# A change to a kernel

A Trainium2 kernel in raw Bass. Each change is traced through the code before it is run; then its result is given, and at the end why.

## The inputs

From the reference program:

~~~python
D_MODEL = 2048
BATCH = 1
SEQ = 256
DEPTH = 2
CHUNK = 64
N_MIXERS = 2
N_A = (DEPTH + 1) // 2
N_B = DEPTH // 2
RMS_EPS = 1e-6
A_HEAD = 64
A_HEADS = D_MODEL // A_HEAD
A_DECAY_LORA = max(32, int(round(1.8 * D_MODEL ** 0.5 / 32)) * 32)
A_AAA_LORA = max(32, int(round(1.8 * D_MODEL ** 0.5 / 32)) * 32)
A_MV_LORA = max(32, int(round(1.3 * D_MODEL ** 0.5 / 32)) * 32)
A_GATE_LORA = max(32, int(round(0.6 * D_MODEL ** 0.8 / 32)) * 32)
A_GN_EPS = A_HEAD * 1e-5
B_HEADS = 16
B_HEAD_DIM = 128
B_KV_RANK = 512
B_IDX_HEADS = 8
B_IDX_DIM = 128
TOPK_MAX = 256
Q_BLOCK = 128
B_Q_W = B_HEADS * B_HEAD_DIM
B_QI_W = B_IDX_HEADS * B_IDX_DIM
B_IN_W = B_Q_W + B_KV_RANK + B_QI_W + B_IDX_DIM + B_IDX_HEADS
B_SCALE = B_HEAD_DIM ** -0.5
B_IDX_W_SCALE = (B_IDX_HEADS ** -0.5) * (B_IDX_DIM ** -0.5)
D_FF = ((8 * D_MODEL // 3 + 255) // 256) * 256
kernel_name = 'hybrid_rwkv7_dsa_adaln_encoder'
~~~

The reference program's inputs, by name, type and shape:

~~~text
x: float32 [1, 256, 2048]
c: float32 [1, 2048]
ada_w: float32 [2, 2048, 12288]
ada_b: float32 [2, 12288]
a_mu: float32 [1, 6, 2048]
a_w_rkv: float32 [1, 3, 2048, 2048]
a_w0: float32 [1, 2048]
a_w1: float32 [1, 2048, 96]
a_w2: float32 [1, 96, 2048]
a_a0: float32 [1, 2048]
a_a1: float32 [1, 2048, 96]
a_a2: float32 [1, 96, 2048]
a_v0: float32 [0, 2048]
a_v1: float32 [0, 2048, 64]
a_v2: float32 [0, 64, 2048]
a_g1: float32 [1, 2048, 256]
a_g2: float32 [1, 256, 2048]
a_k_k: float32 [1, 2048]
a_k_a: float32 [1, 2048]
a_r_k: float32 [1, 32, 64]
a_ln_w: float32 [1, 2048]
a_ln_b: float32 [1, 2048]
a_w_o: float32 [1, 2048, 2048]
b_w_in: float32 [1, 2048, 3720]
b_kv_norm: float32 [1, 512]
b_kidx_norm: float32 [1, 128]
b_w_uk: float32 [1, 16, 128, 512]
b_w_uv: float32 [1, 16, 512, 128]
b_w_o: float32 [1, 2048, 2048]
f_w1: float32 [2, 2048, 5632]
f_w3: float32 [2, 2048, 5632]
f_w2: float32 [2, 5632, 2048]
final_norm: float32 [2048]
~~~

## The kernel

This version passes the check below. Parts that the changes do not touch are left out, as marked.

~~~python
from contextlib import ExitStack
import concourse.bass as bass
from concourse import mybir
P = 128
T = 256
D = 2048
KT = D // P
FF = 5632
FT = FF // P
HD = 64
C = 64
NC = T // C
COLS = 256
UK = 4
UNIT = UK * COLS
RAW, SPL = 8, 4
# ... lines 17 to 45 left out
class Evac:
# ... lines 47 to 57 left out
    def small_out(self, act, i, g, used):
# ... lines 59 to 61 left out
        p.nc.scalar.activation(self.small[:, g], p.ps[:, 2 * g:2 * g + 2, T:2 * T], ACT.Copy).then_inc(p.s(f"small_out{g}"), 1)
# ... lines 63 to 87 left out
        at = 16 * self.scale + k
# ... lines 89 to 93 left out
        at = 16 * self.shift + k
# ... lines 95 to 98 left out
        at = 16 * self.shift + k
        p.nc.vector.scalar_tensor_tensor(p.act_lo[:, k, :], p.nt[:, k % 4, :], p.mod[:, at:at + 1],
                                         p.act_hi[:, k, :].bitcast(F32), ADD, SUB).then_inc(p.s("act_ready"), 1)
class Mixed:
# ... lines 103 to 113 left out
    def m1(self, act, k, c):
# ... lines 115 to 117 left out
        p.nc.scalar.activation(p.m1[:, c % 2:c % 2 + 1, :], p.hpad[:, bass.ds(k, 1), 1:T + 1], ACT.Copy,
# ... lines 119 to 124 left out
    def copy(self, act, k, c):
        p = self.p
        act.wait_ge(p.s("mixed"), k + (self.m0 + 1))
        p.nc.scalar.activation(self.hi[:, bass.ds(k, 1), :], p.mixf[:, c:c + 1, :], ACT.Copy).then_inc(p.s("act_hi"), 1)
# ... lines 129 to 136 left out
    def low(self, dve, k, c=None):
        p = self.p
        c = k % 4 if c is None else c
# ... lines 140 to 156 left out
class MixedWhole:
# ... lines 158 to 160 left out
    def act_one(self, act, mu, k, step, c):
        p = self.p
        act.wait_ge(p.s("mixed"), step + (self.m0 - 1))
        p.nc.scalar.activation(p.m1[:, c % 2:c % 2 + 1, :], p.hpad[:, bass.ds(k, 1), 1:T + 1], ACT.Copy,
# ... lines 165 to 182 left out
class ToScratch(Evac):
# ... lines 184 to 192 left out
    def pool(self, pool):
        p = self.p
        with pool.Fori(0, self.n) as i:
# ... lines 196 to 199 left out
class AddGated(Evac):
# ... lines 201 to 230 left out
    def scaled(self, act, m):
        p = self.p
        p.nc.scalar.activation(p.fin[:, bass.ds(m, 1), :], p.x[:, bass.ds(m, 1), :], ACT.Copy,
# ... lines 234 to 251 left out
    def last_act(self, act):
# ... lines 253 to 259 left out
        act.sem_inc(p.s("small_out1"), 1)
        act.sem_inc(p.s("group_taken1"), 1)
# ... lines 262 to 273 left out
class Glu(Evac):
# ... lines 275 to 278 left out
    def act(self, act, i, g, used):
# ... lines 280 to 285 left out
        else:
            act.wait_ge(s("hidden"), i + (self.c + 2))
            nc.scalar.activation(p.hid_hi[:, bass.ds(i * 2, 2), :], p.hf[:], ACT.Copy).then_inc(s("hid_hi"), 1)
# ... lines 289 to 307 left out
class ToProj(Evac):
# ... lines 309 to 314 left out
    def dve_end(self, dve):
# ... lines 316 to 319 left out
        dve.sem_inc(p.s("proj_done"), 1)
# ... lines 321 to 328 left out
class Linear:
# ... lines 330 to 342 left out
        self.stretches, at = [], 0
# ... lines 344 to 351 left out
    def over(self, eng, lo, hi, body):
        if hi - lo == 1:
            body(lo)
        elif hi > lo:
            with eng.Fori(lo, hi) as i:
# ... lines 357 to 361 left out
    def sync(self, sp):
# ... lines 363 to 365 left out
        def raw_pair(i, source, a, r):
            for u in range(RAW):
                if source is not None:
                    sp.wait_ge(s("unit_split"), i * 8 + (self.s0 + u + 1))
                    p.load_unit(sp, u, source(i, u))
                if a is not None and u % 4 == 1:
# ... lines 372 to 425 left out
        at = 1 if self.order or s0 == 0 else 0
# ... lines 427 to 437 left out
    def vector(self, dve):
# ... lines 439 to 457 left out
        for lo, hi, a in self.stretches:
            def body(i, tail=False):
                for u in range(4, 7):
                    p.split_lo(dve, i, u, s0, size)
                if a is not None:
# ... lines 463 to 465 left out
                if tail and evac.by_tile:
                    if a is not None:
# ... lines 468 to 476 left out
                for u in range(4):
                    if a is not None and u == 3:
# ... lines 479 to 486 left out
            def ordered():
# ... lines 488 to 490 left out
                if a is not None:
# ... lines 492 to 499 left out
                if a is not None:
# ... lines 501 to 512 left out
            if a is not None and (a + 2 * (hi - lo)) % 16 == 0:
# ... lines 514 to 547 left out
        at = 0
# ... lines 549 to 561 left out
class Loras:
# ... lines 563 to 610 left out
    def take(self, act, n):
# ... lines 612 to 615 left out
        if q == 2:
            nc.scalar.activation(self.out(q, t), o, ACT.Copy).then_inc(s("lora_taken"), 1)
# ... lines 618 to 622 left out
    def scalar(self, act):
# ... lines 624 to 631 left out
        nc.scalar.activation(p.lhid[0:96, 1, :], ps[0:96, 5, 0:T], ACT.Copy).then_inc(s("lora_taken"), 1)
# ... lines 633 to 645 left out
        at = slice(ADA_LORA, ADA_FIRST)
# ... lines 647 to 684 left out
    def tensor(self, pe):
        p, nc, s, ps = self.p, self.p.nc, self.p.s, self.p.ps
        for n, units, kt, cols, banks, done in self.inner:
# ... lines 688 to 702 left out
            pe.sem_inc(s("lora_in"), 1)
# ... lines 704 to 707 left out
class Entry:
# ... lines 709 to 813 left out
    def m1(self, act, q, k):
# ... lines 815 to 817 left out
        at = 16 * self.inputs[q][0] + k
        p.nc.scalar.activation(p.m1[:, n % 2, :], p.hpad[:, k, 1:T + 1], ACT.Copy, scale=p.omu[:, at:at + 1]).then_inc(p.s("mix_m1"), 1)
# ... lines 820 to 824 left out
        to = p.mixf[:, k % 4, :] if q else self.inputs[0][1][:, k, :]
        at = PV_MU + 16 * self.inputs[q][0] + k
        p.nc.vector.scalar_tensor_tensor(to, p.hpad[:, k, 0:T], p.pv[:, at:at + 1], p.m1[:, n % 2, :], MUL,
                                         ADD).then_inc(p.s("mixed"), 1)
    def high(self, act, k):
        p = self.p
        act.wait_ge(p.s("mixed"), self.nth(1, k) + 1)
        p.nc.scalar.activation(self.inputs[1][1][:, k, 0, :], p.mixf[:, k % 4, :], ACT.Copy).then_inc(p.s("act_hi"), 1)
# ... lines 833 to 843 left out
    def scalar(self, act):
# ... lines 845 to 866 left out
        nc.scalar.activation(p.ada_ring[:, 0, 0:2 * 512], p.ps[:, 0:2, :].rearrange("p b t -> p (b t)"), ACT.Copy).then_inc(s("group_taken0"), 1)
        act.sem_inc(s("small_out0"), 1)
        act.sem_inc(s("small_out1"), 1)
        act.wait_ge(s("first_used"), 2 * KT)
        nc.scalar.activation(p.ada_ring[:, 1, 0:2 * 512], p.ps[:, 4:6, :].rearrange("p b t -> p (b t)"), ACT.Copy).then_inc(s("rest_taken"), 1)
    def vector(self, dve):
# ... lines 873 to 920 left out
        dve.sem_inc(s("ada_loaded0"), 16 * KT)
        dve.sem_inc(s("ada_loaded1"), 16 * KT)
# ... lines 923 to 926 left out
    def tensor(self, pe):
# ... lines 928 to 947 left out
        with pe.Fori(1, KT // 4) as i:
# ... lines 949 to 951 left out
class Attention:
# ... lines 953 to 958 left out
    def __init__(self, prog, following):
# ... lines 960 to 965 left out
        self.taken = prog.cgs_of_proj
# ... lines 967 to 976 left out
    def pool(self, pool):
        pool.sem_inc(self.p.s("cleared"), 1)
# ... lines 979 to 982 left out
    def sync(self, sp):
# ... lines 984 to 988 left out
        def more(n):
# ... lines 990 to 996 left out
        for n in range(self.early):
            more(n)
        for k in range(HEADS):
# ... lines 1000 to 1002 left out
            for h, what in self.plan[k]:
                if what:
                    more(h)
# ... lines 1006 to 1013 left out
    def take_expanded(self, act, h):
        p, s = self.p, self.p.s
        act.wait_ge(s("vhp"), h + 1)
        p.nc.scalar.activation(p.kv[:, h].rearrange("p a t -> p (a t)"), p.ps[:, 1 + h % 2, :], ACT.Copy).then_inc(s("kv"), 1)
# ... lines 1018 to 1037 left out
    def scalar(self, act):
# ... lines 1039 to 1042 left out
        for g in range(2):
            act.wait_ge(s(f"group_taken{g}"), self.taken - 2)
# ... lines 1045 to 1050 left out
        nc.scalar.activation(p.small_beside_proj[:, 0], ps[:, 4:6, T:2 * T], ACT.Copy).then_inc(s("key_small"), 1)
# ... lines 1052 to 1069 left out
        for k in range(HEADS):
# ... lines 1071 to 1075 left out
            nc.scalar.activation(p.pT[k % 2][:], ps[:, 6 + k % 2, 0:3 * P], ACT.Copy).then_inc(s("pT"), 1)
# ... lines 1077 to 1085 left out
    def take_out(self, act, k):
        p, s = self.p, self.p.s
        act.wait_ge(s("outp"), k + 1)
        p.nc.scalar.activation(p.hid_hi[:, k:k + 1, :], p.ps[:, 3:4, 0:T], ACT.Copy).then_inc(s("o_hi"), 1)
# ... lines 1090 to 1118 left out
    def vector(self, dve):
# ... lines 1120 to 1149 left out
        for n in range(TOPK // 8):
            for qt in range(2):
                src = (p.wrk if n else p.sco)[:, qt, 0:width[qt]]
                if n:
                    dve.wait_ge(s("taken"), 2 * (n - 1) + qt + 1)
                nc.vector.max(p.top8[:, qt, :], src).then_inc(s("top8"), 1)
            for qt in range(2):
                src = (p.wrk if n else p.sco)[:, qt, 0:width[qt]]
                dve.wait_ge(s("top8"), 2 * n + qt + 1)
                nc.vector.match_replace(p.wrk[:, qt, 0:width[qt]], p.top8[:, qt, :], src, TAKEN).then_inc(s("taken"), 1)
        barr = (p.barr[:, 0:P], p.barr[:, P:P + T])
        for qt in range(2):
            dve.wait_ge(s("taken"), TOPK // 4 - 1 + qt)
# ... lines 1163 to 1228 left out
    def output_unit(self, pe, u):
        p, s = self.p, self.p.s
        if u == 0:
            pe.wait_ge(s("group_taken0"), self.taken)
# ... lines 1233 to 1311 left out
class Program:
# ... lines 1313 to 1333 left out
    def s(self, name):
        if name not in self.sems:
            self.sems[name] = self.nc.alloc_semaphore(name)
        return self.sems[name]
# ... lines 1338 to 1341 left out
    def arm(self, eng, names):
        for name in names:
            eng.sem_inc(self.s(name), 1)
    def layout(self):
        nc = self.nc
        at = [16512]
        def place(name, shape, dt=F32, offset=None):
# ... lines 1349 to 1351 left out
            if offset is None:
# ... lines 1353 to 1393 left out
        more = v("first_ring", [P, 2, D], o_split + 4 * SPL * UNIT)
        self.first_ring = [self.ada_ring[:, 0, :], self.ada_ring[:, 1, :], more[:, 0, :], more[:, 1, :]]
# ... lines 1396 to 1413 left out
        self.R = []
# ... lines 1415 to 1422 left out
        for j in range(2):
# ... lines 1424 to 1430 left out
            b["bon"] = [rw(f"bon{q}_{j}", [P, T]) for q in range(2)]
            for n in ("XE", "BF"):
# ... lines 1433 to 1441 left out
            for n in ("be", "ka", "vb", "g", "Ls", "Pn", "q1", "rk", "kk", "k2", "rb", "y", "yc", "yr", "yo"):
# ... lines 1443 to 1476 left out
    def load_first(self, sp, phase):
        if phase is None:
# ... lines 1479 to 1481 left out
    def split_hi(self, act, i, u, s0, p0, n):
# ... lines 1483 to 1486 left out
        self.nc.scalar.activation(self.whi[:, u % SPL, 0:n], self.raw[:, u, 0:n], ACT.Copy).then_inc(self.s("hi_ready"), 1)
# ... lines 1488 to 1537 left out
        at = slice(16 * piece, 16 * piece + 16)
# ... lines 1539 to 1582 left out
    def rwkv(self, loras):
        nc, s, ps, R = self.nc, self.mixing_sem, self.ps, self.R
# ... lines 1585 to 1602 left out
        L = KT // 2
        TILES = (2 * KT - (ADA_FIRST - ADA_LORA)) // L
# ... lines 1605 to 1609 left out
        def at(eng, i, name, j):
            wait(eng, name, i * 2 + (j + 1 + one(name)))
# ... lines 1612 to 1622 left out
        def sync(sp):
# ... lines 1624 to 1634 left out
            def tiles(i):
                for j in range(2):
                    for n in ("bon", "vb", "kka"):
# ... lines 1638 to 1644 left out
            def body(i, more):
                ada(i, 4, 5)
                ada(i + 1, 0, 1, 2)
                if more:
# ... lines 1649 to 1662 left out
            with sp.Fori(0, L - 2) as i:
                body(i, True)
            loras.sync_rest(sp, range(4))
            body(L - 2, False)
            loras.sync_rest(sp, range(4, 8))
            ada(L - 1, 4, 5)
            gates(L - 1)
        def scalar(act):
            def copy(name, dst, src, scale=1.0):
                nc.scalar.activation(dst, src, ACT.Copy, scale=scale).then_inc(s(name), 1)
            def col(i, first, j):
                return self.pv[:, bass.ds(i * 2 + (first + j), 1)]
            def prep_v(i):
                for j in range(2):
                    b = R[j]
                    act.wait_ge(s(f"in_loaded{j}"), i * 32 + 32)
                    past(act, i, "ka")
                    nc.scalar.activation(b["q1"][:], b["in"][:, 1, :], ACT.Copy, scale=col(i, PV_KK, j)).then_inc(s("q1"), 1)
            def prep_square(i):
                for j in range(2):
                    at(act, i, "q1", j)
                    nc.scalar.activation(R[j]["kk"][:], R[j]["q1"][:], ACT.Square).then_inc(s("sq"), 1)
            def prep_values(i):
                for j in range(2):
                    past(act, i, "VK")
                    copy("vb", R[j]["vb"][:], R[j]["in"][:, 2, :])
            def prep_exp(i):
                for j in range(2):
                    b = R[j]
                    at(act, i, "Ls", j)
                    past(act, i, "Pi_end")
                    nc.scalar.activation(b["Pi"][:, :, 1:], chunks(b["Ls"][:]), ACT.Exp, scale=DEC).then_inc(s("Pi"), 1)
                    nc.scalar.activation(b["Pn"][:], b["Ls"][:], ACT.Exp, scale=-DEC).then_inc(s("Pn"), 1)
            def prep_sums(i):
                for j in range(2):
                    at(act, i, "bon", j)
                    past(act, i, "kkn")
                    nc.scalar.activation(R[j]["rk"][:], bank(j, 0), ACT.Relu, bias=self.cst[:, 4:5]).then_inc(s("ssc"), 1)
            def prep_norm(i):
                for j in range(2):
                    at(act, i, "ssc", j)
                    nc.scalar.activation(R[j]["rk"][:], R[j]["rk"][:], ACT.Ln, scale=65536.0, bias=self.cst[:, 5:6]).then_inc(s("lnk"), 1)
                for j in range(2):
                    at(act, i, "lnk", j)
                    nc.scalar.activation(R[j]["rk"][:], R[j]["rk"][:], ACT.Exp, scale=-0.5, bias=self.cst[:, 2:3]).then_inc(s("rkn"), 1)
            def take_y(i):
                for j in range(2):
                    at(act, i, "Yp", j)
                    past(act, i, "yg")
                    b = R[j]
                    if j == 0:
                        nc.scalar.activation(b["yc"][:], bank(j, 0), ACT.Copy).then_inc(s("y0"), 1)
                    else:
                        nc.scalar.activation(b["yc"][H[1]], bank(j, 0)[H[0]], ACT.Copy)
# ... lines 1717 to 1727 stand in the diff
                    at(act, i, "lnv", j)
                    nc.scalar.activation(R[j]["yr"][:], R[j]["yr"][:], ACT.Exp, scale=-0.5).then_inc(s("rsv"), 1)
            def rounded(i):
                for j in range(2):
                    at(act, i, "yg", j)
                    nc.scalar.activation(self.hid_hi[:, bass.ds(i * 2 + j, 1), :], R[j]["yo"][:].unsqueeze(1), ACT.Copy).then_inc(s("y_hi"), 1)
            def keep(i):
                for j in range(2):
                    at(act, i, "al", j)
                    past(act, i, "Yp")
                    b = R[j]
                    if j == 0:
                        copy("kept", b["rho_al_kept"][:, 1:NC], b["rho_al"][:, 1:NC])
                    else:
                        nc.scalar.activation(b["rho_al_kept"][H[1], 1:NC], b["rho_al"][H[0], 1:NC], ACT.Copy)
                        copy("kept", b["rho_al_kept"][H[0], 1:NC], b["rho_al"][H[1], 1:NC])
            def evac(i, name, dst, b):
                for j in range(2):
                    at(act, i, name + "p", j)
                    copy(name, R[j][dst][:], two(j, b))
            def stage_M(i, post):
                if post:
                    take_y(i - 1)
                for j in range(2):
                    at(act, i, "M1p", j)
                    b = R[j]
                    ends = b["Pi"][:, :, C]
                    if j == 0:
                        copy("Pi_end", b["Pi_end"][:, 0:NC], ends)
                    else:
                        nc.scalar.activation(b["Pi_end"][H[1], 0:NC], ends[H[0]], ACT.Copy)
                        copy("Pi_end", b["Pi_end"][H[0], 0:NC], ends[H[1]])
            def stage_N(i, post, prep):
                if prep:
                    prep_v(i + 1)
                evac(i, "DX2", "DX2", 2)
                if prep:
                    prep_square(i + 1)
                if post:
                    centred_square(i - 1)
# ... lines 1768 to 1773 stand in the diff
                    log_variance(i - 1)
                evac(i, "D8B", "D8B", 2)
                if post:
                    inverse_root(i - 1)
                if prep:
                    prep_values(i + 1)
                    prep_exp(i + 1)
                evac(i, "TZ16", "DX2", 2)
                keep(i)
                if not prep:
                    at(act, i, "kept", 0)
                    self.split_hi(act, 0, 2, s0, p0, UNIT)
                evac(i, "TZ32", "DX4", 2)
                if prep:
                    prep_sums(i + 1)
            def stage_C(i, post, prep):
                for c in range(NC):
                    for j in range(2):
                        act.wait_ge(s("Rp"), i * 8 + (2 * c + j + 1))
                        copy("R", R[j]["Rr"][:], bank(j, 2, slice(c * HD, (c + 1) * HD)))
                    if prep and c == 0:
                        prep_norm(i + 1)
                    if c < NC - 1:
                        for j in range(2):
                            act.wait_ge(s("Sp"), i * 6 + (2 * c + j + 1))
                            nc.scalar.activation(R[j]["S"][:], bank(j, 1, slice(c * HD, (c + 1) * HD)), ACT.Copy,
                                                 scale=R[j]["Pi_end"][:, c:c + 1]).then_inc(s("S"), 1)
                    elif post:
                        rounded(i - 1)
            nc.scalar.preload_act_table_set("natural_log_exp_and_others")
            gate = loras.taken_first
            loras.take(act, gate)
            prep_v(0)
            prep_square(0)
            loras.take(act, gate + 1)
            prep_values(0)
            loras.take(act, gate + 2)
            prep_exp(0)
            loras.take(act, gate + 3)
            loras.take(act, gate + 4)
            prep_sums(0)
            prep_norm(0)
            for n in range(5, 8):
                loras.take(act, gate + n)
            stage_M(0, False)
            stage_N(0, False, True)
            stage_C(0, False, True)
            stage_M(1, True)
            for i in range(1, L - 2, 2):
                stage_N(i, True, True)
                stage_C(i, True, True)
                stage_M(i + 1, True)
                stage_N(i + 1, True, True)
                stage_C(i + 1, True, True)
                stage_M(i + 2, True)
            stage_N(L - 1, True, False)
            stage_C(L - 1, True, False)
            take_y(L - 1)
            centred_square(L - 1)
            log_variance(L - 1)
            inverse_root(L - 1)
            rounded(L - 1)
        def vector(dve):
            def tt(name, out, a, b, op):
                nc.vector.tensor_tensor(out, a, b, op).then_inc(s(name), 1)
            def col(i, first, j):
                return self.pv[:, bass.ds(i * 2 + (first + j), 1)]
            def prep_a(i):
                for j in range(2):
                    b = R[j]
                    dve.wait_ge(s(f"in_loaded{j}"), i * 32 + 32)
                    past(dve, i, "Pn")
                    nc.vector.tensor_tensor_scan(b["Ls"][:], self.carry[:], b["in"][:, 3, :], 0.0, MUL, ADD).then_inc(s("Ls"), 1)
            def prep_b(i, j):
                b = R[j]
                r, k, v, sw, a = (b["in"][:, n, :] for n in range(5))
                nc.vector.tensor_scalar(b["k2"][:], a, col(i, PV_KA, j), self.omka[:, bass.ds(i * 2 + j, 1)], MUL, ADD).then_inc(s("t1"), 1)
                at(dve, i, "t1", j)
                tt("k2", b["k2"][:], b["k2"][:], k, MUL)
                at(dve, i, "k2", j)
                nc.vector.scalar_tensor_tensor(b["rb"][:], r, col(i, PV_RK, j), b["k2"][:], MUL, MUL).then_inc(s("rb"), 1)
            def prep_c(i, q):
                for j in range(2):
                    at(dve, i, "rbs", j)
                    past2(dve, i, "yb")
                    tt("bon", R[j]["bon"][q][:], bank(j, 0, RIGHT), R[j]["in"][:, 2, :], MUL)
            def prep_d(i, j):
                b = R[j]
                at(dve, i, "Pn", j)
                past(dve, i, "M2p")
                past(dve, i, "kept")
                tt("rho", b["rho_al"][:, :, 1], chunks(b["in"][:, 0, :]), b["Pi"][:, :, 1:], MUL)
                past(dve, i, "D8Bp")
                tt("ka", b["ka"][:], b["k2"][:], b["Pn"][:], MUL)
            def prep_e(i, j):
                b = R[j]
                at(dve, i, "rkn", j)
                tt("kkn", b["kk"][:], b["q1"][:], b["rk"][:], MUL)
                at(dve, i, "kkn", j)
                tt("kka", b["q1"][:], b["kk"][:], b["in"][:, 4, :], MUL)
# ... lines 1874 to 1876 left out
            def stage_M(i):
                for j in range(2):
                    b = R[j]
                    at(dve, i, "M1p", j)
                    tt("XE", b["XE"][:], pairs_of(j, 1), bc_pairs(self.m_XE), MUL)
                    at(dve, i, "M3p", j)
                    tt("Dd", b["Dd"][:], heads4(bank(j, 3)), bc(self.m_D), MUL)
                rest_of_M3(i)
                for j in range(2):
                    b = R[j]
                    at(dve, i, "XE", j)
                    tt("P1", b["W"][:], bc(self.ident64), b["XE"][:, :, 0], SUB)
# ... lines 1889 to 1892 left out
            def keys(i):
                for j in range(2):
                    at(dve, i, "M2p", j)
                    tt("BF", R[j]["BF"][:], pairs_of(j, 0), bc_pairs(self.m_BF), MUL)
            def normed(i):
                for j in range(2):
                    b = R[j]
                    at(dve, i, "rsv", j)
                    tt("yn", b["y"][:], b["yc"][:], b["yr"][:], MUL)
            def gated_in(i, q):
                for j in range(2):
                    b = R[j]
                    at(dve, i, "yn", j)
                    at(dve, i, "bon", j)
                    nc.vector.scalar_tensor_tensor(b["y"][:], b["y"][:], col(i, PV_LNW, j), b["bon"][q][:], MUL, ADD).then_inc(s("yb"), 1)
# ... lines 1908 to 1933 left out
            def stage_N(i, q, post, prep):
                keys(i)
                if prep:
                    prep_a(i + 1)
                adas(i, 2)
                grow(i, "P2", 3, ADD, "P1")
                if prep:
                    for j in range(2):
                        prep_b(i + 1, j)
                grow(i, "P3", 3, ADD, "P2")
                grow(i, "P4", 3, ADD, "P3")
                if post:
                    normed(i - 1)
                    gated_in(i - 1, 1 - q)
                grow(i, "W32", 1, SUB, "P4")
                if prep:
                    prep_c(i + 1, 1 - q)
                adas(i, 3, 4)
                if i >= 2:
                    remainder(i - 2)
                adas(i, 5)
                grow(i, "W64", 3, SUB, "W32")
            def stage_C(i, post, prep):
                for c in range(NC):
                    for j in range(2):
                        dve.wait_ge(s("Up"), i * 8 + (2 * c + j + 1))
                        nc.vector.tensor_copy(R[j]["Uu"][:], bank(j, 3, slice(c * HD, (c + 1) * HD))).then_inc(s("U"), 1)
                    if c == 0:
                        if prep:
                            for j in range(2):
                                prep_d(i + 1, j)
                        ada_sums(i)
                    if c in (1, 2) and prep:
                        prep_e(i + 1, c - 1)
                    if prep and c % 2:
                        adas(i + 1, c // 2)
                    if c == 2 and post:
                        gated(i - 1)
            prep_a(0)
            for j in range(2):
                nc.vector.memset(R[j]["Pi"][:, :, 0:1], 1.0).then_inc(s("Pi_first"), 1)
            dve.wait_ge(s("Pi_first"), 2)
            for j in range(2):
                prep_b(0, j)
            prep_c(0, 0)
            for j in range(2):
                prep_d(0, j)
                prep_e(0, j)
            stage_M(0)
            adas(0, 0, 1)
            stage_N(0, 0, False, True)
            stage_C(0, False, True)
            stage_M(1)
            for i in range(1, L - 2, 2):
                stage_N(i, 1, True, True)
                stage_C(i, True, True)
                stage_M(i + 1)
# ... lines 1991 to 1996 stand in the diff
            dve.wait_ge(s("ada_half"), L * HALVES)
            dve.sem_inc(s("ada_added"), L * TILES)
            for u in range(2):
                dve.sem_inc(s(f"ada_loaded{u}"), 8 * (L * TILES + (ADA_FIRST - ADA_LORA)))
            at(dve, L - 1, "Yp", 0)
            for u in range(2):
                self.split_lo(dve, 0, u, s0, UNIT)
            normed(L - 1)
            gated_in(L - 1, 1)
            gated(L - 1)
            remainder(L - 1)
            self.split_lo(dve, 0, 2, s0, UNIT)
        def tensor(pe):
            def go():
                pe.sem_inc(s("go"), 1)
            def both(o, lhsT, rhs, start=True, stop=True, turned=0):
                for h in range(2):
                    last = nc.tensor.matmul(o[H[h ^ turned]], lhsT[H[h]], rhs[H[h]], start=start, stop=stop, skip_group_check=True)
                return last
            ones64 = self.ones[:, 0:HD]
            def mm4(j, b, side, lhsT, rhs):
                o = bank(j, b, side)
                for c in range(NC):
                    last = both(o[:, c * HD:(c + 1) * HD], lhsT[:, c], rhs[:, c])
                return last
            def turn4(j, b, side, src, ident):
                o = bank(j, b, side)
                for c in range(NC):
                    last = both(o[:, c * HD:(c + 1) * HD], src[:, c], ident)
                return last
            def beside4(b, side, lhsT, rhs, name=None):
                for c in range(NC):
                    for j in range(2):
                        last = both(bank(j, b, side)[:, c * HD:(c + 1) * HD], lhsT(j)[:, c], rhs(j, c), turned=j)
                        if name and c == NC - 1:
                            last.then_inc(s(name), 1)
            def prep(i, j):
                b = R[j]
                at(pe, i, "sq", j)
                at(pe, i, "rb", j)
                go()
                both(bank(j, 0), ones64, b["kk"])
                both(bank(j, 0, RIGHT), ones64, b["rb"]).then_inc(s("rbs"), 1)
            def pairs(b, lhsT, name):
                for c in range(NC):
                    for j in range(2):
                        last = both(ps[:, 4 * j + b, c * P:(c + 1) * P], lhsT(j)[:, c], R[j]["rho_al"][:, c].rearrange("p q n -> p (q n)"), turned=j)
                        if c == NC - 1:
                            last.then_inc(s(name), 1)
            def var(i, j):
# ... lines 2047 to 2061 stand in the diff
                    for n in names:
                        at(pe, i, n, j)
                    go()
                return needs
            def stage_N(i):
                needs = needs_of(i)
                for j in range(2):
                    b = R[j]
                    needs(j, "XE", "Dd")
                    mm4(j, 2, LEFT, b["XE"][:, :, 0], b["Dd"])
                    mm4(j, 2, RIGHT, b["Dd"], b["XE"][:, :, 0]).then_inc(s("DX2p"), 1)
                needs(1, "vb")
                beside4(1, LEFT, lambda j: chunks(R[j]["vb"][:]), lambda j, c: self.centre64)
                beside4(1, RIGHT, lambda j: chunks(R[j]["ka"][:]), lambda j, c: self.ident64, "VKp")
                for j in range(2):
                    D2, X2 = R[j]["DX2"][:, 0], R[j]["DX2"][:, 1]
                    needs(j, "DX2")
                    mm4(j, 2, LEFT, X2, D2)
                    mm4(j, 2, RIGHT, D2, X2).then_inc(s("DX4p"), 1)
# ... lines 2081 to 2087 stand in the diff
                for j in range(2):
                    if j:
                        at(pe, i, "be_turned", j)
                        go()
                    mm4(j, 2, LEFT, R[j]["DX4"][:, 1], R[j]["DX4"][:, 0]).then_inc(s("D8Bp"), 1)
                for j in range(2):
# ... lines 2094 to 2101 stand in the diff
                for j in range(2):
# ... lines 2103 to 2110 stand in the diff
                for j in range(2):
                    needs(j, "W32")
                    turn4(j, 2, LEFT, R[j]["W"], self.ident64)
                    mm4(j, 2, RIGHT, R[j]["A"][:, 1], R[j]["W"]).then_inc(s("TZ32p"), 1)
                for j in range(2):
                    b = R[j]
# ... lines 2117 to 2123 stand in the diff
                        b = R[j]
                        o = bank(j, 2, col)
                        both(o, b["BF"][:, c, 0], b["VK"][:, 0, c], start=True, stop=False)
                        if c == 1:
                            at(pe, i, "kept", j)
                        pe.wait_ge(s("S"), i * 6 + (2 * (c - 1) + j + 1))
                        go()
                        both(o, b["rho_al_kept"][:, c, 0], b["S"][:], start=False, stop=True).then_inc(s("Rp"), 1)
                    for j in range(2):
# ... lines 2133 to 2143 stand in the diff
                            both(o, b["S"][:], b["rho_al_kept"][:, c, 1], start=False, stop=False)
                        else:
                            at(pe, i, "W64", j)
                        pe.wait_ge(s("R"), i * 8 + (2 * c + j + 1))
                        go()
                        both(bank(j, 3, col), b["W"][:, c], b["Rr"][:], start=True, stop=True).then_inc(s("Up"), 1)
                    for j in range(2):
                        b = R[j]
                        if c < NC - 1:
                            o = bank(j, 1, col)
                            both(o, b["VK"][:, 1, c], b["VK"][:, 0, c], start=True, stop=False)
                            if c:
                                both(o, self.ident64, b["S"][:], start=False, stop=False)
                            pe.wait_ge(s("U"), i * 8 + (2 * c + j + 1))
                            go()
                            both(o, b["D8B"][:, 1, c], b["Uu"][:], start=False, stop=True).then_inc(s("Sp"), 1)
                        else:
                            pe.wait_ge(s("U"), i * 8 + (2 * c + j + 1))
                            go()
                        last = both(bank(j, 0, col), b["Uu"][:], b["XE"][:, c, 1], start=False, stop=True)
                        if c == NC - 1:
                            last.then_inc(s("Yp"), 1)
            gate = loras.taken_first
            for n in range(4):
                loras.product(pe, gate + n)
            pe.wait_ge(s("lora_taken"), 3 + gate)
            for j in range(2):
                prep(0, j)
# ... lines 2172 to 2191 stand in the diff
                pe.wait_ge(self.s("unit_split"), s0 + u + 1)
                pe.wait_ge(s("y_lo"), UK * (u + 1))
                self.multiply(u, UK, UK * u, KT, COLS, ((0, P), (P, 2 * P)), self.hid, (0, 1)).then_inc(self.s("unit_used"), 1)
        return Stage(sync, scalar, vector, tensor)
    def ffn(self, layer, pieces, following):
        I = self.i
        runs = ((0, 16), (16, 16), (32, 12))
        phases = []
        for t0, nt in runs:
            phases.append((dict(source=self.unit_sources(I["up"][layer, 4 * t0:4 * (t0 + nt)]), size=UNIT), nt // 2, UK))
            phases.append((dict(source=self.unit_sources(I[f"down{t0}"][layer]), size=nt // 4 * COLS), 4, nt // 4))
        linears, up = [], None
        for n, (phase, pairs, kt) in enumerate(phases):
            after = phases[n + 1][0] if n + 1 < len(phases) else following
            if n % 2 == 0:
                prepare = None if n else Normed(self, 6 * layer + 3, 6 * layer + 4)
                up = Glu(self, pairs)
                linears.append(Linear(self, phase, pairs, after, self.act, prepare, up, pieces[n], order=None if n else GROUPS_LAST))
            else:
                linears.append(Linear(self, phase, pairs, after, self.hid, None, AddGated(self, 6 * layer + 5, n == 5, n == 5, n == 5 and layer == 1),
                                      pieces[n], kt, ready=up))
        return linears
    def ffn_first(self, layer):
        return dict(source=GROUPS_LAST.source(self.unit_sources(self.i["up"][layer])), size=UNIT)
    def build(self):
        I = self.i
        rkv = [dict(source=self.unit_sources(I["w_kv"][q - 1]), size=UNIT) if q else None for q in range(3)]
        w1, a1, g1 = (I[n][0].rearrange("(k p) n -> p k n", p=P) for n in ("a_w1", "a_a1", "a_g1"))
        def lora_inner(i, u):
            if u < 2 or u >= 6:
                return (w1 if u < 2 else a1)[:, (u % 2) * 8:(u % 2 + 1) * 8, :], (8, 96)
            return g1[:, (u - 2) * 4:(u - 1) * 4, :], (4, 256)
        w_o = dict(source=self.unit_sources(I["w_oa"]))
        halves = (self.act, self.hid, self.act)
        entry = Entry(self, I["w_r"], rkv[1], ((0, self.first_mix), (2, halves[1])))
        phases, before = [entry], entry
        for q in (1, 2):
            after = Mixed(self, 3, halves[2]) if q == 1 else MixedWhole(self, [(1, self.lmix[0]), (5, self.lmix[2])])
            phases.append(Linear(self, rkv[q], 4, rkv[2] if q == 1 else dict(source=lora_inner), halves[q], None,
                                 ToScratch(self, q, 4), [(0, 4, 8 * q + 24)], beside=(after,), ready=before))
            before = after
        loras = Loras(self, w_o)
        phases += [loras, self.rwkv(loras)]
        for name in ("squared", "square_added", "sums_zeroed", "x_added", "normed", "sigmoid", "silu", "hid_hi", "cleared", "tile_done", "half_gated"):
            self.s(name)
        self.together(*phases)
        if self.stop in (1, 2):
            return
        local = self.mixing_only | {"first_rows_stored", "rows_stored", "gate_stored", "lora_in", "lora_out",
                                    "lora_taken", "native_used", "lora_mods", "lora_rows0", "lora_rows1", "lora_rows2"} | set(ENTRY_ONLY)
        self.nc.clear_and_free_semaphores([self.sems.pop(n) for n in sorted(local)])
        hid = self.hid
        dsa_in = dict(source=GROUPS_LAST.source(self.unit_sources(I["w_in"])), size=UNIT)
# ... lines 2245 to 2303 left out
~~~

## The check

Each version is built for the chip and then run in the instruction-level simulator with its race detector on. The run must end, and the outputs must be finite and agree with the reference within bounds. A version can fail by a data race, a semaphore race, a deadlock, NaN or inf, wrong values, a read of memory that it has not written, or a refusal by the build. The simulator fills memory that was never written with NaN and refuses most reads of bytes that still belong to an earlier tile. The race detector takes semaphore waits and drains, with what follows from them, as order. Queue order serves between TensorE's matmuls and transposes, except in the row-tile case below; on another engine it does not order a compute instruction's write after an earlier compute instruction's read, whatever the distance. It also counts as data races, when nothing orders them, two engines on one PSUM bank and 32-partition quadrant, reads included; two matmuls from different row tiles of one tiling mode into one bank and quadrant; and two Pool instructions in which different Q7 cores both read or both write the same 16 partitions, the cores being counted from each operand's start partition. A wait on an engine's compute instruction covers its earlier compute instructions. Most reads of SBUF or PSUM bytes last written under another tensor's name are refused, padding included.

## Change 1, to the kernel above

~~~diff
--- before.py
+++ after.py
@@ -1717,11 +1717,11 @@
                         nc.scalar.activation(b["yc"][H[0]], bank(j, 0)[H[1]], ACT.Copy).then_inc(s("y0"), 1)
             def centred_square(i):
                 for j in range(2):
-                    at(act, i, "y0", j)
+                    at(act, i + 1, "y0", j)
                     nc.scalar.activation(R[j]["yr"][:], R[j]["yc"][:], ACT.Square).then_inc(s("ycsq"), 1)
             def log_variance(i):
                 for j in range(2):
-                    at(act, i, "varp", j)
+                    at(act, i + 1, "varp", j)
                     nc.scalar.activation(R[j]["yr"][:], bank(j, 0), ACT.Ln, scale=1.0 / HD, bias=self.cst[:, 1:2]).then_inc(s("lnv"), 1)
             def inverse_root(i):
                 for j in range(2):
@@ -1768,6 +1768,9 @@
                 evac(i, "DX4", "DX4", 2)
                 evac(i, "VK", "VK", 1)
                 if not prep:
+                    for name in ("sq", "ssc"):
+                        act.wait_ge(s(name), 2 * L)
+                        act.sem_inc(s(name), 2)
                     self.split_hi(act, 0, 0, s0, p0, UNIT)
                     self.split_hi(act, 0, 1, s0, p0, UNIT)
                 if post:
@@ -1991,6 +1994,9 @@
                 stage_N(i + 1, 0, True, True)
                 stage_C(i + 1, True, True)
                 stage_M(i + 2)
+            for name in ("rb", "bon"):
+                dve.wait_ge(s(name), 2 * L)
+                dve.sem_inc(s(name), 2)
             stage_N(L - 1, 1, True, False)
             stage_C(L - 1, True, False)
             remainder(L - 2)
@@ -2047,15 +2053,14 @@
                 at(pe, i, "ycsq", j)
                 go()
                 both(bank(j, 0), ones64, R[j]["yr"]).then_inc(s("varp"), 1)
-            def stage_M(i, taken):
+            def stage_M(i):
                 at(pe, i, "be", 1)
                 go()
                 be = lambda j: chunks(R[j]["be"][:])
                 pairs(1, be, "M1p")
                 beside4(3, LEFT, lambda j: R[j]["rho_al"][:, :, 0], lambda j, c: be(j)[:, c], "M3p")
-                if taken is not None:
-                    at(pe, taken, "y0", 1)
-                    go()
+                at(pe, i, "y0", 1)
+                go()
                 pairs(0, lambda j: chunks(R[j]["ka"][:]), "M2p")
             def needs_of(i):
                 def needs(j, *names):
@@ -2081,7 +2086,7 @@
                 for j in range(2):
                     needs(j, "P1", "A")
                     mm4(j, 3, LEFT, R[j]["DX2"][:, 0], R[j]["W"]).then_inc(s("P2p"), 1)
-            def stage_W(i, more):
+            def stage_W(i):
                 needs = needs_of(i)
                 needs(1, "DX4")
                 beside4(2, RIGHT, lambda j: chunks(R[j]["be"][:]), lambda j, c: self.minus64, "be_turned")
@@ -2094,8 +2099,7 @@
                     needs(j, "P2")
                     mm4(j, 3, LEFT, R[j]["DX4"][:, 0], R[j]["W"]).then_inc(s("P3p"), 1)
                 needs(1, "D8B")
-                if more:
-                    prep(i + 1, 0)
+                prep(i + 1, 0)
                 for j in range(2):
                     needs(j, "P3")
                     mm4(j, 3, LEFT, R[j]["D8B"][:, 0], R[j]["W"]).then_inc(s("P4p"), 1)
@@ -2103,8 +2107,7 @@
                     needs(j, "P4")
                     turn4(j, 2, LEFT, R[j]["W"], self.ident64)
                     mm4(j, 2, RIGHT, R[j]["A"][:, 0], R[j]["W"]).then_inc(s("TZ16p"), 1)
-                if more:
-                    prep(i + 1, 1)
+                prep(i + 1, 1)
                 for j in range(2):
                     needs(j, "TZ16", "VK")
                     mm4(j, 1, LEFT, R[j]["DX2"][:, 0], R[j]["DX2"][:, 1]).then_inc(s("W32p"), 1)
@@ -2117,7 +2120,7 @@
                     needs(j, "TZ32")
                     mm4(j, 3, LEFT, b["DX4"][:, 0], b["DX4"][:, 1]).then_inc(s("W64p"), 1)
                     both(bank(j, 2, slice(0, HD)), b["BF"][:, 0, 0], b["VK"][:, 0, 0]).then_inc(s("Rp"), 1)
-            def stage_C(i, more):
+            def stage_C(i):
                 for c in range(NC):
                     col = slice(c * HD, (c + 1) * HD)
                     for j in range(2) if c else ():
@@ -2133,11 +2136,8 @@
                         b = R[j]
                         o = bank(j, 0, col)
                         if c == 0:
-                            if more:
-                                at(pe, i + 1, "bon", j)
-                                at(pe, i + 1, "ssc", j)
-                            else:
-                                at(pe, i - 1, "lnv", j)
+                            at(pe, i + 1, "bon", j)
+                            at(pe, i + 1, "ssc", j)
                             go()
                         both(o, b["VK"][:, 0, c], b["BF"][:, c, 1], start=True, stop=False)
                         if c:
@@ -2172,20 +2172,18 @@
             for n in range(4, 8):
                 loras.product(pe, gate + n)
             pe.wait_ge(s("lora_taken"), loras.groups_taken)
-            stage_M(0, None)
-            stage_N(0)
-            with nc.Fori(0, L - 1, engines=[pe.engine], hint_back_edge=True, head_slot={pe.engine: 0}) as i:
-                stage_W(i, True)
-                stage_C(i, True)
-                stage_M(i + 1, i)
-                stage_N(i + 1)
-                at(pe, i + 1, "BF", 1)
+            pe.sem_inc(s("y0"), 2)
+            pe.sem_inc(s("ycsq"), 2)
+            with nc.Fori(0, L, engines=[pe.engine], hint_back_edge=True, head_slot={pe.engine: 0}) as i:
+                stage_M(i)
+                stage_N(i)
+                at(pe, i, "BF", 1)
                 for j in range(2):
                     var(i, j)
-            stage_W(L - 1, False)
-            stage_C(L - 1, False)
+                stage_W(i)
+                stage_C(i)
             for j in range(2):
-                var(L - 1, j)
+                var(L, j)
             at(pe, L - 1, "lnv", 0)
             pe.wait_ge(self.s("group_taken0"), c0 + 1)
             for u in range(3):
~~~

### Trace

1. The hunks in order:
 - ACT `centred_square`, `log_variance`: the waits on `y0` and `varp` rise by one iteration (2 counts).
 - ACT `stage_N` with `not prep` (the last, i = L-1): waits `sq` and `ssc` at 2L, then adds 2 to each.
 - DVE before the last `stage_N`: waits `rb` and `bon` at 2L, then adds 2 to each.
 - PE `stage_M`: the `taken` argument goes; `y0` is always waited at index i.
 - PE `stage_W`: `prep(i + 1, 0)` and `prep(i + 1, 1)` become unconditional; they touch `kk`, `rb` and bank(j, 0).
 - PE `stage_C`: the `bon` and `ssc` waits at i+1 are always made; the `lnv` wait of the last trip goes.
 - PE driver: `y0` and `ycsq` get 2 up front; a single Fori(0, L) runs M, N, the `BF` wait, var(i), W, C; then var(L). The operands are R[j]["yr"] and bank(j, 0).

2. Sizes. D = 2048 and P = 128 give KT = 16 and L = KT // 2 = 8. `at` waits for i*2 + (j + 1 + one(name)). The body of `one` is left out, so counts below are written without it; the same offset applies before and after for one name.

3. `y0` on PE. Before, stage_M(i+1, i) waited for 2i+2 real increments. Now stage_M(i+1) waits for 2i+4, of which 2 are PE's own. At i = 0 the wait is 2 and `pe.sem_inc(s("y0"), 2)` meets it. At i = 4 it is 10, that is 8 real ones, take_y(0..3). At i = 7 it is 16, 14 real ones, take_y(0..6), and ACT's last loop trip issues `stage_M(i + 2, True)` = stage_M(7), holding take_y(6). The count matches.

4. Can two sources meet an ACT wait on `y0`? centred_square(0), j = 0 waits for 3. ACT itself has added at most 2 by then, so PE's 2 are needed. ACT's first increment follows `at(act, i, "Yp", j)`, and the `Yp` matmuls come after PE's sem_inc in PE's stream. No ambiguity arises, which closes this one.

5. `ycsq` and `varp`. In the new numbering var(1) waits for 3, meaning PE's 2 plus centred_square(0) with j = 0. log_variance(0) waits `varp` at 3, the third var product, which is var(1, 0). At the end log_variance(7) waits at 17 and 18; nine calls, var(0) to var(8), give 18. These counts agree and give no hang.

6. What does var(0) read? The changed loop, trip i = 0, runs stage_M(0), stage_N(0), the `BF` wait and then `var(i, j)`. Its wait `at(pe, i, "ycsq", j)` asks for 1 and then 2, both supplied by `pe.sem_inc(s("ycsq"), 2)`. Then comes `both(bank(j, 0), ones64, R[j]["yr"]).then_inc(s("varp"), 1)`. This is a genuine matmul with `yr` as the moving operand, not a count alone.

7. Who has written `yr` by then? The printed writers are centred_square (`R[j]["yr"][:], R[j]["yc"][:], ACT.Square`), log_variance and inverse_root. The first centred_square is centred_square(0), called in stage_N(1, True, True); `stage_N(0, False, True)` has post False and skips it. It also needs y0 >= 3, from take_y(0), which needs `Yp` of iteration 0. PE raises that in stage_C(0), after var(0) in the same trip. So no schedule lets these writers fill `yr` before var(0, 0).

8. Could some other instruction fill it? The printed DVE prologue memsets only `R[j]["Pi"][:, :, 0:1]`. No hunk adds a write of `yr`. The layout lines after the name list holding "yr" are left out; if those bytes overlay earlier phases' buffers, they were last written under another name, which the check refuses too. If they were never written, they hold NaN. Either case is a refused read. The later start=True of prep(1) overwrites the result in bank 0, but that does not undo the read.

9. Last-trip prep(8). `sq` waits 17 and 18: sixteen real plus ACT's 2. `rb` is the same with DVE's 2. It reads `kk` and `rb`, last written for iteration 7, so those bytes have an owner. It writes bank(j, 0) after needs(1, "D8B"). ACT issues log_variance(6) before evac(7, "D8B"), and a wait on the latter covers the former, so the ACT read of bank 0 is finished. DVE's `BF` reads are covered by the `BF` wait.

10. Are the extra increments placed safely? On ACT `sq` and `ssc` are waited to 16 first, then raised to 18, and ACT is their only source. On DVE `rb` and `bon` behave alike. PE cannot hang there: ACT gives its 2 before evac "D8B", DVE gives its 2 before stage_N(7).

11. stage_C(7), c = 0. The removed wait on `lnv` protected bank 0 from ACT's read of log_variance(6). The D8B wait of stage_W(7) covers that read, as in step 9, and prep(8) and stage_C are TensorE writes in queue order. This closes.

12. var(8) after the loop waits `ycsq` at 17 and 18, centred_square(7), which follows take_y(7) and `Yp` of iteration 7. It is the old var(7), with `yr` written. Closed.

13. Weighing. The counts and the bank order hold. The peeled prologue used to keep var away from the first trip; the padded `ycsq` removes that guard, and var(0, 0) reads `yr` before any printed write, on every schedule. It comes in the first loop trip, before the last-trip changes. The remaining doubt is an unseen initialisation of `yr`. The forecast is a refused read of unwritten, or otherwise owned, memory.

Verdict before the run: it reads memory that it has not written, or goes out of bounds (chance of passing: 9 in 100).

### Result

The version read memory that it had not written, or went out of bounds.

~~~text
RuntimeError: Attempt to read data for sbuf tensor yr0_138 (id: 95) accessed memory that's potentially conflicting with
  - lmix1_94 (line 1355, 
~~~

## Trying a fix

Steps 6 to 8 found this. The message, cut after its first owner, names `yr0_138` (id 95): `R[0]["yr"]`, read by var(0, 0) while `lmix1_94` (line 1355) still owns bytes. A repair must write both `yr` before `ycsq` counts 2; ACT after stage_M(0) can, past the lora reads.

~~~diff
--- before.py
+++ after.py
@@ -1820,4 +1820,7 @@
                 loras.take(act, gate + n)
             stage_M(0, False)
+            for j in range(2):
+                at(act, 0, "Pn", j)
+                copy("ycsq", R[j]["yr"][:], R[j]["Pn"][:])
             stage_N(0, False, True)
             stage_C(0, False, True)
@@ -2174,5 +2177,4 @@
             pe.wait_ge(s("lora_taken"), loras.groups_taken)
             pe.sem_inc(s("y0"), 2)
-            pe.sem_inc(s("ycsq"), 2)
             with nc.Fori(0, L, engines=[pe.engine], hint_back_edge=True, head_slot={pe.engine: 0}) as i:
                 stage_M(i)
~~~

The two copies supply the first two `ycsq` counts, so later counts stay. ACT has waited for `M1p`, behind the lora products; its copies wait on no later PE work. `Pn` is rewritten only after the `q1` wait of prep_square(1), which covers the copies' reads. prep(1) overwrites the product. The risk is an unseen live owner of the `yr` bytes, or a last-trip fault that the refused read hid. Chance of passing: 80 in 100.

The patched version passed the check.

The run confirms the cause and that filler counted on `ycsq` suffices for the check; it was not run on a chip. It mainly quiets the check: `var(0, j)` still makes a discarded product, now behind two extra ACT copies and their `Pn` waits. "A repair must write both `yr`" is too strong: `var` could stay out of trip 0, untested. That the lora products read `lmix1` is likely, as their lines are left out.

## Why change 1 failed

The deciding rule is the check's: most reads of bytes last written under another tensor's name are refused, this matmul's among them, even where the result is thrown away. Before the change, `var(0, j)` stood behind `stage_C(0)` and real `ycsq` increments from `centred_square(0)`.

By the code, and by the Trainium skill's PSUM page, where a `first_mm` matmul overwrites, a chip would discard the stale product too. Only the checker objects (not run on a chip).

The trace in hindsight. The forecast was right. Steps 6 and 7 decided it. One sentence of step 13 is false: the peeled prologue did not keep `var` away from the first trip, since the old loop also ran `var(0, j)` in trip 0, but after `stage_C(0)` and behind a wait on real `ycsq` increments. The forecast does not rest on it. Recounted: `stage_M(4)` waits `y0` at 10, 8 of them real; `stage_M(7)` at 16, 14 real; nine `var` calls for each j give 18 on `varp`. Step 8 left two cases open because the layout is left out; the message points to the overlay, not to never-written memory. Step 2 left `one(name)` unseen. Steps 9 to 12, on the padded last trip, fit the patched version, which keeps those lines. The trace named no second fault.

To carry over. When a peeled loop pass is folded in and its waits are met by bare semaphore increments, check for each instruction that now runs earlier, or once more, who wrote its operands, under that name and ordered before its read, even if its result is thrown away.
